# A change to a kernel

A Trainium2 kernel in Tile. Each change is traced through the code before it is run; then its result is given, and at the end why.

## The inputs

From the reference program:

~~~python
D_MODEL = 1024
BATCH = 1
SEQ = 1024
DEPTH = 2
PLE_DIM = 256
HEAD_DIM = 64
DA_HEADS = 4
DA_V = 2 * HEAD_DIM
DA_QK = DA_HEADS * 2 * HEAD_DIM
DA_WIDTH = DA_HEADS * DA_V
MLA_HEADS = 8
MLA_NOPE = 64
MLA_ROPE = 32
MLA_V = 64
MLA_Q_RANK = 256
MLA_KV_RANK = 128
MLA_WIDTH = MLA_HEADS * MLA_V
SW_HEADS = 8
SW_KV_HEADS = 2
SW_GROUP = SW_HEADS // SW_KV_HEADS
SW_WINDOW = 128
SW_WIDTH = SW_HEADS * HEAD_DIM
N_BRANCHES = 3
REL_BUCKETS = 32
REL_MAX_DIST = 128
BIAS_HEADS = DA_HEADS + SW_HEADS
Q_BLOCK = 128
ROPE_THETA = 10000.0
EPS = 1e-6
NEG = -1e30
IN_SIZES = (DA_QK, DA_QK, DA_WIDTH, DA_WIDTH,
            MLA_Q_RANK, MLA_KV_RANK, MLA_ROPE, MLA_WIDTH,
            SW_HEADS * HEAD_DIM, SW_KV_HEADS * HEAD_DIM, SW_KV_HEADS * HEAD_DIM, SW_WIDTH,
            N_BRANCHES * D_MODEL)
IN_TOTAL = sum(IN_SIZES)
kernel_name = "hybrid_diffattn_mla_swa_gated_merge"
_drawn_inputs = setup_inputs
def setup_inputs(seed: int = 0) -> dict:
    key = jax.random.key(seed)
    ks = jax.random.split(key, 24)
    f32 = jnp.float32
    def nrm(k, shape, scale):
        return jax.random.normal(k, shape, f32) * scale
    def gain(k, shape):
        return 1.0 + 0.05 * jax.random.normal(k, shape, f32)
    start = jax.random.randint(ks[2], (BATCH, 1), 0, 4096, dtype=jnp.int32)
    positions = start + jnp.arange(SEQ, dtype=jnp.int32)[None, :]
    return {
        "x": nrm(ks[0], (BATCH, SEQ, D_MODEL), 1.0),
        "p": nrm(ks[1], (DEPTH, BATCH, SEQ, PLE_DIM), 1.0),
        "positions": positions,
        "rel_bias": nrm(ks[3], (REL_BUCKETS, BIAS_HEADS), 0.3),
        "norm_pre": gain(ks[4], (DEPTH, D_MODEL)),
        "norm_post": gain(ks[5], (DEPTH, D_MODEL)),
        "w_in": nrm(ks[6], (DEPTH, D_MODEL, IN_TOTAL), D_MODEL ** -0.5),
        "da_lambda": nrm(ks[7], (DEPTH, 4, HEAD_DIM), 0.1),
        "da_subln": gain(ks[8], (DEPTH, DA_V)),
        "mla_q_norm": gain(ks[9], (DEPTH, MLA_Q_RANK)),
        "mla_w_qb": nrm(ks[10], (DEPTH, MLA_Q_RANK, MLA_HEADS * (MLA_NOPE + MLA_ROPE)), MLA_Q_RANK ** -0.5),
        "mla_kv_norm": gain(ks[11], (DEPTH, MLA_KV_RANK)),
        "mla_w_kvb": nrm(ks[12], (DEPTH, MLA_KV_RANK, MLA_HEADS * (MLA_NOPE + MLA_V)), MLA_KV_RANK ** -0.5),
        "sw_sinks": nrm(ks[13], (DEPTH, SW_HEADS), 0.5),
        "w_br_a": nrm(ks[14], (DEPTH, DA_WIDTH, D_MODEL), DA_WIDTH ** -0.5),
        "w_br_b": nrm(ks[15], (DEPTH, MLA_WIDTH, D_MODEL), MLA_WIDTH ** -0.5),
        "w_br_c": nrm(ks[16], (DEPTH, SW_WIDTH, D_MODEL), SW_WIDTH ** -0.5),
        "w_out": nrm(ks[17], (DEPTH, D_MODEL, D_MODEL), D_MODEL ** -0.5),
        "w_ple_gate": nrm(ks[18], (DEPTH, D_MODEL, D_MODEL), D_MODEL ** -0.5),
        "w_ple_proj": nrm(ks[19], (DEPTH, PLE_DIM, D_MODEL), PLE_DIM ** -0.5),
    }
def setup_inputs(seed=0):
    import zlib
    import numpy as np
    out = dict(_drawn_inputs(seed))
    spreads = {}
    factors = {'mla_q_norm': 6.614, 'mla_kv_norm': 3.902, 'sw_sinks': 8.0}
    for name, (base, spread) in spreads.items():
        noise = np.random.default_rng([zlib.crc32(name.encode()), seed]).standard_normal(out[name].shape)
        drawn = base * np.exp(spread * noise) if base else spread * noise
        out[name] = __import__('jax').numpy.asarray(drawn.astype(out[name].dtype))
    for name, factor in factors.items():
        out[name] = (out[name] * factor).astype(out[name].dtype)
    return out
~~~

## The kernel

This version passes the check below. Parts that the changes do not touch are left out, as marked.

~~~python
import math
from contextlib import ExitStack
import numpy as np
import concourse.bacc as _bacc
import concourse.bass as bass
import concourse.tile as tile
from concourse import mybir
from concourse.bass_utils import run_bass_kernel_spmd
F32 = mybir.dt.float32
F32R = mybir.dt.float32r
I32 = mybir.dt.int32
AF = mybir.ActivationFunctionType
ALU = mybir.AluOpType
AX = mybir.AxisListType
P = 128
S = 1024
D = 1024
DEPTH = 2
KT = D // P
# ... lines 20 to 22 left out
FILL = (3, 2, 2, 1, 1, 5, 3)
BANKS = dict(mm=3, av=1, sc=2, tr=2)
OFF = dict(aq=0, ak=512, av=1024, az=1536, bq=2048, bkv=2304, bkr=2432, bz=2464,
           cq=2976, ck=3488, cv=3616, cz=3744, g=4256)
# ... lines 27 to 47 left out
class Builder:
    def __init__(self, tc, ctx, io):
        self.tc, self.nc, self.ctx, self.io = tc, tc.nc, ctx, io
        self.n = 0
    def uid(self, s):
        self.n += 1
        return f"{s}_{self.n}"
# ... lines 55 to 57 left out
    def copy(self, eng, out, in_, scale=None):
# ... lines 59 to 70 left out
    def split(self, H, L, src, he="a", le="v", scale=None):
        nc = self.nc
        self.copy(he, H, src, scale)
        h = H.bitcast(F32)
        if scale is None:
            (nc.vector if le == "v" else nc.gpsimd).tensor_tensor(L, src, h, ALU.subtract)
        else:
            nc.vector.scalar_tensor_tensor(L, src, scale, h, ALU.mult, ALU.subtract)
    def keep(self, ins):
        return self.tc.keep_in_program_order(ins)
    def mm(self, ps, terms):
        n = len(terms)
        for i, (w, x) in enumerate(terms):
            self.nc.tensor.matmul(ps, w, x, start=i == 0, stop=i == n - 1)
    def setup(self):
        nc, io = self.nc, self.io
        cp = self.pool("const")
        self.cp = cp
        self.big = self.pool("big")
# ... lines 90 to 124 left out
        self.ps = self.pool("psum", space=bass.MemoryType.PSUM)
        self.dr = self.pool("dram", space=bass.MemoryType.DRAM)
        self.xT_d = self.dr.tile([D, S], F32, name="xT_d")
        self.o_d = {(l, b): self.dr.tile([512, S], F32, name=f"o_d{l}{b}")
                    for l in range(DEPTH) for b in "abc"}
        self.g_d = self.dr.tile([3 * D, S], F32, name="g_d")
        self.z_d = {(l, b): self.dr.tile([512, S], F32, name=f"z_d{l}{b}")
# ... lines 132 to 136 left out
        self.vecs = [{"pre": pre[l]} for l in range(DEPTH)]
    def setup_vecs(self):
        nc, io, cp = self.nc, self.io, self.cp
# ... lines 140 to 150 left out
    def setup_lambda(self, tp):
        nc, io = self.nc, self.io
        for l in range(DEPTH):
# ... lines 154 to 160 left out
            sm = tp.tile([P, 2], F32, tag="sm", name=f"sm{l}")
# ... lines 162 to 168 left out
            sub = self.cp.tile([P, 1], F32, name=f"sub{l}")
# ... lines 170 to 240 left out
    def load_raw(self, src, pool=None, bufs=2, tag="w"):
        kt, n = src.shape[0] // P, src.shape[1]
        raw = (pool or self.w).tile([P, kt, n], F32, tag=tag + "r", bufs=bufs, name=self.uid("wr"))
        self.nc.sync.dma_start(raw, src.rearrange("(k p) n -> p k n", p=P))
        return raw
    def load_w(self, src, arr=None, le="v", pool=None, bufs=2, tag="w"):
        pool = pool or self.w
        kt, n = src.shape[0] // P, src.shape[1]
        raw = self.W0.pop(0) if self.W0 else self.load_raw(src, pool, bufs, tag)
        if arr is not None:
            return arr(raw)
        H = pool.tile([P, kt, n], F32R, tag=tag + "H", bufs=bufs, name=self.uid("wH"))
        L = pool.tile([P, kt, n], F32R, tag=tag + "L", bufs=bufs, name=self.uid("wL"))
        with self.tc.high_priority():
            self.split(H, L, raw, he="a", le=le)
        return H, L
    def psum(self, tag):
        return self.ps.tile([P, 512], F32, tag=tag, bufs=BANKS[tag],
                            name=self.uid(tag))
# ... lines 260 to 270 left out
    def unit(self, W, kts, rhs, evac, c0=0, halves=(0, 1), m=P, tag="mm"):
        H, L = W
        for hf in halves:
            ps = self.psum(tag)
            yield from self.group(ps[:m], kts, lambda kt: (H[:, kt, c0:c0 + m], L[:, kt, c0:c0 + m]),
                                  lambda kt: rhs[hf][kt])
            with self.tc.high_priority():
                evac(hf, ps)
            yield
    def big_tiles(self):
        return [[tuple(self.big.tile([P, 512], F32R, tag="big", bufs=32, name=self.uid("big"))
# ... lines 282 to 284 left out
    def later(self, *gens, front=False):
        gens = list(gens)
        if front:
            i = 1 if self.fillers and self.fillers[0] is self.started else 0
            self.fillers[i:i] = gens
        else:
            self.fillers += gens
        return gens
    def fill(self, n):
        while n > 0 and self.fillers:
            self.started = self.fillers[0]
            try:
                next(self.fillers[0])
                n -= 1
            except StopIteration:
                self.fillers.pop(0)
    def drain(self, *gens):
        if self.fillers and self.fillers[0] is self.started and self.started not in gens:
            gens = (self.started, *gens)
        for g in gens:
            for _ in g:
                pass
            if g in self.fillers:
                self.fillers.remove(g)
    @staticmethod
    def by_halves(*units):
        for hf in range(2):
            for u in units:
                for _ in range(5):
                    next(u)
        for u in units:
            next(u, None)
    def weave(self, gen, n):
        for _ in gen:
            self.fill(n)
    def sq_add(self, pool, st, src, eng="g"):
        nc = self.nc
        if st is None:
            acc = pool.tile([P, 512], F32, tag="acc", bufs=2, name=self.uid("acc"))
            nc.scalar.activation(acc, src, AF.Square)
            return acc
        sq = pool.tile([P, 512], F32, tag="sq", bufs=2, name=self.uid("sq"))
        nc.scalar.activation(sq, src, AF.Square)
        (nc.gpsimd if eng == "g" else nc.vector).tensor_tensor(st, st, sq, ALU.add)
        return st
    def rstd(self, pool, acc, n):
        nc = self.nc
        ps = self.psum("tr")
# ... lines 333 to 335 left out
        st = pool.tile([P, 4], F32, tag="rs", bufs=2, name=self.uid("rs"))
        nc.scalar.activation(st, ps[:, 0:4], AF.Sqrt, bias=self.eps, scale=1.0 / n)
        nc.vector.reciprocal(st, st)
        dg = pool.tile([P, 4, P], F32, tag="dg", bufs=1, name=self.uid("dg"))
        rs = self.psum("tr")
        for t in range(4):
            nc.vector.tensor_scalar(dg[:, t], self.ident, st[:, t:t + 1], None, ALU.mult)
# ... lines 343 to 345 left out
    def norm_split(self, pool, x, w, rs, H, L, he="a", le="v"):
# ... lines 347 to 349 left out
        self.split(H, L, m, he, le)
    def entry(self):
        nc = self.nc
        w = self.vecs[0]["pre"]
        self.hT = self.big_tiles()
        pl = self.pe
        for hf in range(2):
            xs = self.x0[hf * 4:hf * 4 + 4]
            for x in xs:
                sq = pl.tile([P, D], F32, tag="xsq", bufs=1, name=self.uid("xsq"))
                st = pl.tile([P, 2], F32, tag="xst", bufs=4, name=self.uid("xst"))
                nc.scalar.activation(sq, x, AF.Square, accum_out=st[:, 0:1])
                nc.scalar.activation(st[:, 0:1], st[:, 0:1], AF.Sqrt, bias=self.eps, scale=1.0 / D)
                nc.vector.reciprocal(st[:, 1:2], st[:, 0:1])
                nc.vector.tensor_scalar(x, x, st[:, 1:2], None, ALU.mult)
            for kt in range(KT):
                ps = self.psum("sc" if kt % 2 else "tr")
# ... lines 367 to 369 left out
                H, L = self.hT[hf][kt]
                wk = w[:, kt:kt + 1]
                nc.scalar.activation(H, ps, AF.Copy, scale=wk)
                nc.vector.scalar_tensor_tensor(L, ps, wk, H.bitcast(F32), ALU.mult, ALU.subtract)
    def z_unit(self, l, b, j):
        W = self.load_w(self.win(l, OFF[b + "z"] + j * P))
        def evac(hf, ps):
            st = self.zp.tile([P, 512], F32, tag="zs", bufs=2, name=self.uid("zs"))
            self.copy("a", st, ps)
            self.nc.sync.dma_start(
                self.z_d[l, b][j * P:(j + 1) * P, hf * 512:(hf + 1) * 512], st)
        yield from self.unit(W, KT, self.hT, evac)
    def g_unit(self, l, bi, j):
        W = self.load_w(self.win(l, OFF["g"] + bi * D + j * P))
        def evac(hf, ps):
            st = self.zp.tile([P, 512], F32, tag="zs", bufs=2, name=self.uid("zs"))
            self.copy("a", st, ps)
            r0 = bi * D + j * P
            self.nc.sync.dma_start(self.g_d[r0:r0 + P, hf * 512:(hf + 1) * 512], st)
        yield from self.unit(W, KT, self.hT, evac)
    def stack_q(self, pool, l, c, tiles):
        W = self.load_w(self.win(l, c))
# ... lines 392 to 407 stand in the diff
        def evac(hf, ps):
            vT = pool.tile([P, 512], F32, tag="vT", bufs=1, name=self.uid("vT"))
            self.copy("a", vT, ps)
            tr = self.psum("tr")
            for t in range(4):
                self.nc.tensor.transpose(tr[:, t * P:(t + 1) * P], vT[:, t * P:(t + 1) * P], self.ident)
            put(hf, tr.rearrange("p (t d) -> p t d", t=4))
        yield from self.unit(W, KT, self.hT, evac)
    def put_rows(self, pool, l, b, R):
        n = R.shape[1]
        tr = self.psum("tr")
        self.nc.tensor.transpose(tr[:n, 0:P], R, self.ident)
# ... lines 420 to 422 left out
    def wt_tiles(self, pool, bufs=2):
        return tuple(pool.tile([P, 512], F32R, tag=t, bufs=bufs, name=self.uid(t)) for t in ("wtH", "wtL"))
    def diag_tiles(self, pool):
        self.diag = [tuple(pool.tile([P, 512], F32R, name=self.uid("wd")) for _ in range(2))
                     for _ in range(2)]
# ... lines 428 to 430 left out
    def sw(self, l):
        nc = self.nc
        with ExitStack() as ctx:
            pl = self.pool("sw", ctx)
            sink = pl.tile([P, 8], F32, name=self.uid("sink"))
            nc.gpsimd.dma_start(sink, self.io["sw_sinks"][l:l + 1, :].to_broadcast([P, 8]))
            bias = pl.tile([P, 8, 256], F32, name=self.uid("swb"))
            nc.gpsimd.dma_start(bias, self.bias_ap(4, 8))
            pe = self.pool("swe", ctx, side="right")
            kA = [pe.tile([P, S], F32R, name=self.uid("kA")) for _ in range(2)]
            qs = [pe.tile([P, S], F32R, name=self.uid("q")) for _ in range(2)]
            kB = [pl.tile([P, S], F32R, name=self.uid("kB")) for _ in range(2)]
            qs += [pl.tile([P, S], F32R, name=self.uid("q")) for _ in range(6)]
            Vp = pl.tile([P, 2, 2, 4, P], F32R, name=self.uid("Vp"))
            self.sums = pl.tile([P, 8, 8], F32, name=self.uid("sums"))
            R = pl.tile([P, 8, 8], F32, name=self.uid("R"))
            def put(hf, tr):
# ... lines 448 to 454 stand in the diff
            rest = self.later(self.stack_q(pl, l, OFF["cq"] + 2 * P, qs[4:6]),
                              self.stack_q(pl, l, OFF["cq"] + 3 * P, qs[6:8]), front=True)
            late = None
            for g in range(2):
                if g == 1:
                    self.drain(*rest)
                    if not l:
                        self.setup_vecs()
                        self.setup_lambda(pl)
                        self.setup_trig(pl)
                for i in range(8):
                    t = self.sw_tile(l, pl, g, i, bias, sink, qs, kA[g], kB[g], Vp)
                    next(t)
                    self.fill(FILL[0])
                    if late:
                        next(late, None)
                    late = t
            self.fill(FILL[0])
            next(late, None)
            nc.vector.reciprocal(R, self.sums)
            self.put_rows(pl, l, "c", R.rearrange("p h i -> p (h i)"))
            self.fill(FILL[5])
    def sw_tile(self, l, pl, g, i, bias, sink, qs, kA, kB, Vp):
        nc = self.nc
        v = self.vecs[l]
        k0 = 0 if i else P
# ... lines 481 to 492 stand in the diff
            pss.append(ps)
        sk = sink[:, g * 4:g * 4 + 4]
        st = pl.tile([P, 3, 4], F32, tag="st", bufs=4, name=self.uid("st"))
        nm, sm, es = st[:, 0], st[:, 1], st[:, 2]
        nc.vector.tensor_tensor(mx, mx, sk, ALU.max)
        nc.vector.tensor_scalar(nm, mx, -1.0, None, ALU.mult)
        nc.vector.tensor_tensor(es, sk, mx, ALU.subtract)
        nc.scalar.activation(es, es, AF.Exp)
        e = pl.tile([P, 4, 256], F32, tag="e", bufs=3, name=self.uid("e"))
        for h in range(4):
            nc.scalar.activation(e[:, h, k0:], pss[h // 2][:, h % 2, k0:], AF.Exp,
                                 bias=nm[:, h:h + 1], accum_out=sm[:, h:h + 1])
        nc.vector.tensor_tensor(self.sums[:, g * 4:g * 4 + 4, i], sm, es, ALU.add)
        yield
        terms = []
        for kk in range(nk):
            tr = self.psum("tr")
            for h in range(4):
                self.nc.tensor.transpose(tr[:, h * P:(h + 1) * P], e[:, h, k0 + kk * P:k0 + (kk + 1) * P],
                                    self.ident)
            H, L = self.wt_tiles(pl, 3)
            self.split(H, L, tr)
# ... lines 515 to 517 left out
        av = self.psum("sc" if i % 2 else "av")
        self.mm(av, terms)
        o = self.fold_halves(pl, av, 512)
        nc.sync.dma_start(
            self.o_d[l, "c"][g * 256:(g + 1) * 256, i * P:(i + 1) * P].rearrange("(h d) q -> d h q", d=64),
            o.rearrange("p (h q) -> p h q", h=4))
    def fold_halves(self, pl, av, n):
        lo = self.zp.tile([64, n], F32, tag="o", bufs=2, name=self.uid("lo"))
        self.copy("a", lo, av[64:128, :n])
        self.nc.vector.tensor_tensor(lo, av[0:64, :n], lo, ALU.add)
        return lo
# ... lines 529 to 538 left out
    def rows(self, pl, n, terms, near, sums):
        nc = self.nc
        ch = self.chunks(n)
        st = pl.tile([P, 2], F32, tag="st", bufs=8, name=self.uid("st"))
        pss = []
        for c, (k0, w) in enumerate(ch):
            ps = self.psum("sc")
            self.mm(ps[:, :w], [(q, k[:, k0:k0 + w]) for q, k in terms])
            near(ps, k0, w)
            nc.vector.tensor_reduce(st[:, c:c + 1], ps[:, :w], AX.X, ALU.max, negate=len(ch) == 1)
            pss.append(ps)
        if len(ch) == 2:
            nc.vector.tensor_reduce(st[:, 0:1], st[:, 0:2], AX.X, ALU.max, negate=True)
        e = pl.tile([P, S], F32, tag="e", bufs=4, name=self.uid("e"))
        for c, (k0, w) in enumerate(ch):
# ... lines 554 to 559 stand in the diff
        av = self.av = self.psum("av")
        self.square_sums(av)
        def add(last):
            for i, (w, x) in enumerate(terms):
                self.nc.tensor.matmul(av[:, 0:256], w, x, start=self.first and not i,
                            stop=last and i == len(terms) - 1)
            self.first = self.first and not terms
            terms.clear()
        self.first = True
        for kp in range(b + 1):
            tr = self.psum("tr")
            if kp == b:
                self.diag.reverse()
            H, L = self.diag[0] if kp == b else self.wt_tiles(pl)
# ... lines 574 to 580 left out
            self.split(H[:, z:], L[:, z:], tr[:, z:])
# ... lines 582 to 585 left out
            yield
# ... lines 587 to 594 left out
            self.squares = None
    def da(self, l):
        nc = self.nc
        v = self.vecs[l]
        with ExitStack() as ctx:
            pl = self.pool("da", ctx)
            bias = pl.tile([P, 4, 256], F32, name=self.uid("dab"))
            nc.sync.dma_start(bias, self.bias_ap(0, 4))
            heads = []
            self.diag_tiles(pl)
            s0 = pl.tile([P, 4, 8], F32, name=self.uid("s0"))
            ms = pl.tile([P, 4, 8], F32, name=self.uid("ms"))
# ... lines 607 to 622 stand in the diff
                self.weave(g, 1)
            late = iter(())
            for h in range(4):
                nxt = []
                for b in range(4):
                    late = self.da_block(l, pl, h, b, heads[h], bias, late)
                    if not b and h < 3:
                        nxt = self.later(*prep(h + 1), front=True)
                self.drain(*nxt)
            self.weave(late, FILL[1])
            self.square_sums(self.psum("av"))
            f = lambda t: t.rearrange("p h i -> p (h i)")
# ... lines 635 to 638 left out
            nc.scalar.activation(ms, ms, AF.Sqrt, bias=self.eps, scale=1.0 / P)
            nc.vector.reciprocal(ms, ms)
            nc.vector.tensor_tensor(ms, ms, s0, ALU.mult)
            self.put_rows(pl, l, "a", ms)
            self.fill(FILL[6])
    def da_block(self, l, pl, h, b, t, bias, late):
        nc = self.nc
        nlam = self.vecs[l]["nlam"]
        ws = []
        for i in (2 * b, 2 * b + 1):
            n = (i + 1) * P
            es = []
            def near(ps, k0, w):
                a = max(n - 256, k0)
                if a < k0 + w:
# ... lines 654 to 666 stand in the diff
                nc.vector.tensor_tensor(s0, sm[:, 0:1], sm[:, 1:2], ALU.add)
                nc.vector.tensor_tensor(sm[:, 2:3], sm[:, 2:3], sm[:, 3:4], ALU.add)
            else:
                nc.gpsimd.tensor_copy(s0, sm[:, 0:1])
            nc.vector.reciprocal(sm[:, 4:5], sm[:, 2:3])
            nc.vector.scalar_tensor_tensor(sm[:, 5:6], sm[:, 4:5], nlam, s0, ALU.mult, ALU.mult)
            nc.vector.scalar_tensor_tensor(
                e0[:, :n], e1[:, :n], sm[:, 5:6], e0[:, :n], ALU.mult, ALU.add)
            ws.append(e0)
            next(late, None)
            self.fill(FILL[1])
        self.weave(late, FILL[2])
        def vterms(kt, H, L):
            return [(t["VH"][:, kt], H), (t["VH"][:, kt], L), (t["VL"][:, kt], H)]
        def rest():
            yield from self.weighted(pl, ws, b, vterms)
# ... lines 683 to 688 left out
            nc.sync.dma_start(self.o_d[l, "a"][h * P:(h + 1) * P, b * 256:(b + 1) * 256], o)
        return rest()
    def mla(self, l):
        nc, io = self.nc, self.io
        v = self.vecs[l]
        with ExitStack() as ctx:
            pl = self.pool("mla", ctx)
            kH = [pl.tile([P, S], F32R, name=self.uid("kH")) for _ in range(2)]
            kL = [pl.tile([P, S], F32R, name=self.uid("kL")) for _ in range(2)]
            cq = [[tuple(pl.tile([P, 512], F32R, name=self.uid("cq")) for _ in range(2))
                   for _ in range(2)] for _ in range(2)]
            ckv = [[tuple(pl.tile([P, 512], F32R, name=self.uid("ckv")) for _ in range(2))]
                   for _ in range(2)]
            tq = pl.tile([P, S], F32, name=self.uid("tq"))
# ... lines 703 to 706 left out
            with ExitStack() as c2:
                self.mla_entry(l, self.pool("mlan", c2), kH, kL, cq, ckv)
# ... lines 709 to 711 left out
            sums = pl.tile([P, 8, 8, 2], F32, name=self.uid("sums"))
            nc.gpsimd.memset(sums, 0.0)
            self.sums = sums
            def prep(h):
                def arr(raw):
                    H = self.w.tile([P, 2, P], F32R, tag="wH", bufs=2, name=self.uid("wH"))
                    L = self.w.tile([P, 2, P], F32R, tag="wL", bufs=2, name=self.uid("wL"))
                    with self.tc.high_priority():
                        for d0, s0, n in ((0, 0, 96), (96, 80, 16), (112, 64, 16)):
                            self.split(H[:, :, d0:d0 + n], L[:, :, d0:d0 + n], raw[:, :, s0:s0 + n])
                    return H, L
                W = self.load_w(io["mla_w_qb"][l][:, h * 96:(h + 1) * 96], arr)
                qH, qL = (pq.tile([P, S], F32R, tag=t, bufs=2, name=self.uid(t)) for t in ("qH", "qL"))
                def evac_q(hf, ps):
                    sl = slice(hf * 512, hf * 512 + 512)
                    m = pq.tile([P, 512], F32, tag="m", bufs=1, name=self.uid("m"))
                    nc.vector.tensor_tensor(m, ps, tq[:, sl], ALU.mult)
                    self.split(qH[:, sl], qL[:, sl], m)
                yield from self.unit(W, 2, cq, evac_q)
                heads.setdefault(h, {})["q"] = qH, qL
            def prep_kv(h):
                u = h % 2
                vp = pl.tile([P, 8, P], F32R, tag="vp", bufs=2, name=self.uid("vp"))
                def evac_kv(hf, ps):
                    sl = slice(hf * 512, hf * 512 + 512)
                    vT = pl.tile([P, 512], F32, tag="vT", name=self.uid("vT"))
                    self.copy("a", vT, ps)
                    self.split(kH[u][0:64, sl], kL[u][0:64, sl], vT[0:64], le="g")
                    tr = self.psum("tr")
# ... lines 741 to 743 left out
                    t4 = slice(hf * 4, hf * 4 + 4)
                    self.split(vp[:, t4, 0:64], vp[:, t4, 64:128],
                               tr[:, 0:256].rearrange("p (t d) -> p t d", t=4))
                W = self.load_w(io["mla_w_kvb"][l][:, h * P:(h + 1) * P])
                yield from self.unit(W, 1, ckv, evac_kv)
                heads.setdefault(h, {}).update(k=(kH[u], kL[u]), vp=vp)
            self.weave(prep(0), 2)
            self.weave(prep_kv(0), 2)
            late = iter(())
            for h in range(8):
                nxt = []
                for b in range(4):
                    late = self.mla_block(l, pl, h, b, late=late, **heads[h])
                    if b == 1 and h < 7:
                        nxt += self.later(prep(h + 1), front=True)
                    if b == 2 and h < 7:
                        nxt += self.later(prep_kv(h + 1), front=True)
                self.drain(*nxt)
            self.weave(late, FILL[3])
            R = pl.tile([P, 8, 8], F32, name=self.uid("R"))
            nc.vector.tensor_tensor(R, sums[:, :, :, 0], sums[:, :, :, 1], ALU.add)
            nc.vector.reciprocal(R, R)
            self.put_rows(pl, l, "b", R.rearrange("p h i -> p (h i)"))
    def mla_entry(self, l, p2, kH, kL, cq, ckv):
        nc = self.nc
        v = self.vecs[l]
        N = 416
        WH = p2.tile([P, KT, N], F32R, name=self.uid("WH"))
        WL = p2.tile([P, KT, N], F32R, name=self.uid("WL"))
        for c in range(4):
            sl = slice(2 * c, 2 * c + 2)
            raw = self.w.tile([P, 2, N], F32, tag="wr", bufs=2, name=self.uid("wr"))
            nc.sync.dma_start(
                raw, self.io["w_in"][l][c * 256:(c + 1) * 256, OFF["bq"]:OFF["bq"] + N]
                .rearrange("(k p) n -> p k n", p=P))
            self.split(WH[:, sl], WL[:, sl], raw)
        for hf in range(2):
            raws = []
            st = p2.tile([P, 2, 4], F32, tag="st", bufs=2, name=self.uid("st"))
            for t in range(4):
                ps = self.psum("mm")
                sl = slice(t * P, (t + 1) * P)
                self.weave(self.group(ps[:, :N], KT,
                                      lambda kt: tuple(x[:, sl] for x in self.hT[hf][kt]),
                                      lambda kt: (WH[:, kt], WL[:, kt])), 1)
                r = p2.tile([P, 512], F32, tag="raw", bufs=5, name=self.uid("raw"))
                nc.vector.tensor_copy(r[:, :N], ps[:, :N])
                sq = p2.tile([P, 256], F32, tag="sq", bufs=2, name=self.uid("sq"))
                nc.scalar.activation(sq, ps[:, 0:256], AF.Square, accum_out=st[:, 0, t:t + 1])
                nc.scalar.activation(sq[:, 0:P], ps[:, 256:384], AF.Square, accum_out=st[:, 1, t:t + 1])
# ... lines 794 to 803 left out
                raws.append(r)
            for a, n in ((0, 256.0), (1, 128.0)):
                nc.scalar.activation(st[:, a], st[:, a], AF.Sqrt, bias=self.eps, scale=1.0 / n)
            nc.vector.reciprocal(st, st)
            for t in range(4):
                for a, sl in ((0, slice(0, 256)), (1, slice(256, 384))):
                    nc.vector.tensor_scalar(raws[t][:, sl], raws[t][:, sl], st[:, a, t:t + 1], None, ALU.mult)
            for j in range(4):
                tr = self.psum("tr")
                for t in range(4):
                    self.nc.tensor.transpose(tr[:, t * P:(t + 1) * P], raws[t][:, j * P:(j + 1) * P], self.ident)
                if j < 3:
                    H, L = cq[hf][j] if j < 2 else ckv[hf][0]
                    w = v["qn"][:, j:j + 1] if j < 2 else v["kvn"]
                    nc.scalar.activation(H, tr, AF.Copy, scale=w)
                    nc.vector.scalar_tensor_tensor(L, tr, w, H.bitcast(F32), ALU.mult, ALU.subtract)
                else:
                    sl = slice(hf * 512, hf * 512 + 512)
                    for u in range(2):
                        self.split(kH[u][64:128, sl], kL[u][64:128, sl], tr[64:128])
    def mla_block(self, l, pl, h, b, q, k, vp, late):
        nc = self.nc
        ws = []
        for i in (2 * b, 2 * b + 1):
            n = (i + 1) * P
            def near(ps, k0, w):
                if k0 + w == n:
                    nc.vector.tensor_tensor(ps[:, w - P:w], ps[:, w - P:w], self.cmask, ALU.add)
            qH, qL = (x[:, i * P:(i + 1) * P] for x in q)
            ws.append(self.rows(pl, n, [(qH, k[0]), (qH, k[1]), (qL, k[0])], near,
                                self.sums[:, h, i]))
            next(late, None)
            self.fill(FILL[3])
        self.weave(late, FILL[4])
        def vterms(kt, H, L):
            return [(vp[:, kt], H), (vp[:, kt], L)]
        def rest():
            yield from self.weighted(pl, ws, b, vterms)
            o = self.fold_halves(pl, self.av, 256)
            nc.sync.dma_start(self.o_d[l, "b"][h * 64:(h + 1) * 64, b * 256:(b + 1) * 256], o)
# ... lines 844 to 904 stand in the diff
                            nc.vector.tensor_tensor(yy, ps, sh, ALU.mult)
                            return
                        nc.vector.tensor_tensor(sh, ps, sh, ALU.mult)
                        if b == "b":
                            nc.gpsimd.tensor_tensor(yy, sh, yy, ALU.add)
                        else:
                            nc.vector.tensor_tensor(yy, sh, yy, ALU.add)
# ... lines 912 to 949 stand in the diff
        with ExitStack() as ctx:
            pl = self.pool("tail", ctx)
            pT = [[tuple(pl.tile([P, 512], F32R, name=self.uid("pT")) for _ in range(2))
                   for _ in range(2)] for _ in range(2)]
            def load_p(hf):
                pt = pl.tile([P, 4, PLE], F32, tag="pt", name=self.uid("pt"))
                nc.sync.dma_start(
                    pt, io["p"][l, 0, hf * 512:(hf + 1) * 512, :].rearrange("(t p) d -> p t d", p=P))
                for kt in range(2):
                    tr = self.psum("tr")
                    for t in range(4):
                        self.nc.tensor.transpose(tr[:, t * P:(t + 1) * P], pt[:, t, kt * P:(kt + 1) * P],
                                            self.ident)
                    self.split(*pT[hf][kt], tr)
            xn = [[pl.tile([P, 512], F32, name=self.uid("xn")) for _ in range(KT)] for _ in range(2)]
# ... lines 965 to 967 left out
            for hf in range(2):
                acc, xs = None, []
                if not l:
                    for t in range(4):
                        x = px.tile([P, D], F32, tag="x", bufs=4, name=self.uid("x"))
                        r0 = (hf * 4 + t) * P
                        nc.sync.dma_start(x, io["x"][0, r0:r0 + P, :])
                        xs.append(x)
                for j in range(KT):
                    W = self.load_w(io["w_out"][l][:, j * P:(j + 1) * P], le="v")
                    def evac(h_, ps):
                        nonlocal acc
                        nc.vector.tensor_copy(xn[hf][j], ps)
                        acc = self.sq_add(pl, acc, ps, "v" if j == KT - 1 else "g")
                    self.drain(self.unit(W, KT, self.yT, evac, halves=(hf,)))
                    if j == KT - 1:
                        load_p(hf)
                rs = self.rstd(pl, acc, D)
                for j in range(KT):
# ... lines 987 to 990 left out
                    else:
                        xo = self.psum("tr")
# ... lines 993 to 998 left out
                    self.split(*xnT[hf][j], x, le="g")
            c2.close()
# ... lines 1001 to 1004 left out
            def put_out(hf, j):
                for t in range(4):
                    tr = self.psum("tr")
# ... lines 1008 to 1013 left out
                    nc.sync.dma_start(io["out"][r0:r0 + P, j * P:(j + 4) * P], ot)
                    yield
            for hf in range(2):
                acc = None
                for j in range(KT):
                    if j % 4 == 0:
                        Wp = self.load_w(io["w_ple_proj"][l][:, j * P:(j + 4) * P], pool=pl, tag="p", bufs=1)
                    W = self.load_w(io["w_ple_gate"][l][:, j * P:(j + 1) * P], le="v")
                    x = xn[hf][j]
                    sg = pl.tile([P, 512], F32, tag="sg", bufs=2, name=self.uid("sg"))
                    def evac_p(h_, ps):
                        self.pp = ps
                    def evac_g(h_, ps):
                        nc.scalar.activation(sg, ps, AF.Sigmoid)
                    self.drain(self.unit(W, KT, xnT, evac_g, halves=(hf,)))
                    for _ in done:
                        pass
                    self.drain(self.unit(Wp, 2, pT, evac_p, c0=(j % 4) * P, halves=(hf,), tag="sc"))
                    end = j == KT - 1
                    nc.vector.tensor_tensor(sg, sg, self.pp, ALU.mult)
                    (nc.vector if end else nc.gpsimd).tensor_tensor(x, x, sg, ALU.add)
# ... lines 1035 to 1039 left out
                if not last:
                    rs = self.rstd(pl, acc, D)
                    for kt in range(KT):
                        self.norm_split(pl, xn[hf][kt], self.vecs[l + 1]["pre"][:, kt:kt + 1], rs,
                                        *self.hT[hf][kt], le="g" if kt % 2 else "v")
            for _ in done:
                pass
    def build(self):
        self.setup()
        self.fillers, self.started, self.squares = [], None, None
# ... lines 1050 to 1053 left out
        for l in range(DEPTH):
# ... lines 1055 to 1059 left out
            if self.fillers:
                self.drain(self.fillers[0])
            self.drain(*zs)
# ... lines 1063 to 1070 left out
def kernel(**inputs):
# ... lines 1072 to 1074 left out
    io = {n: nc.dram_tensor(n, a.shape, mybir.dt.from_np(a.dtype), kind="ExternalInput").ap()
          for n, a in arrays.items()}
    io["out"] = nc.dram_tensor("out_0_dram", (S, D), F32, kind="ExternalOutput").ap()
# ... lines 1078 to 1081 left out
~~~

## The check

Each version is built for the chip and then run in the instruction-level simulator with its race detector on. The run must end, and the outputs must be finite and agree with the reference within bounds. A version can fail by a data race, a semaphore race, a deadlock, NaN or inf, wrong values, a read of memory that it has not written, or a refusal by the build. The simulator fills memory that was never written with NaN and refuses most reads of bytes that still belong to an earlier tile. Tile gives a tile its slot at its first write; tiles of one tag take their slots in the order in which the code first writes them, while other ready work may be reordered; a deadlock over slots is found when the kernel is built.

## Change 1, to the kernel above

~~~diff
--- before.py
+++ after.py
@@ -392,16 +392,19 @@
         def evac(hf, ps):
             sl = slice(hf * 512, hf * 512 + 512)
             for m in range(2):
-                self.split(tiles[m][0:64, sl], tiles[m][64:128, sl], ps[m * 64:m * 64 + 64], scale=0.125)
+                a, b = slice(m * 64, m * 64 + 64), slice(64 - m * 64, 128 - m * 64)
+                self.split(tiles[m][a, sl], tiles[m][b, sl], ps[a], scale=0.125)
         yield from self.unit(W, KT, self.hT, evac)
-    def stack_k(self, pool, l, c, tiles, swapped):
+    def stack_k(self, pool, l, c, tiles, low, both=False):
         W = self.load_w(self.win(l, c))
         def evac(hf, ps):
             sl = slice(hf * 512, hf * 512 + 512)
             for m in range(2):
-                self.split(tiles[m][0:64, sl], tiles[m][64:128, sl], ps[m * 64:m * 64 + 64])
-                self.nc.sync.dma_start(swapped[m][0:64, sl].bitcast(F32), tiles[m][64:128, sl].bitcast(F32))
-                self.nc.sync.dma_start(swapped[m][64:128, sl].bitcast(F32), tiles[m][0:64, sl].bitcast(F32))
+                a, b = slice(m * 64, m * 64 + 64), slice(64 - m * 64, 128 - m * 64)
+                lo = low[m] if both else low
+                self.split(tiles[m][a, sl], lo[a, sl], ps[a])
+                for t in (tiles[m], lo) if both else (tiles[m],):
+                    self.nc.sync.dma_start(t[b, sl].bitcast(F32), t[a, sl].bitcast(F32))
         yield from self.unit(W, KT, self.hT, evac)
     def v_unit(self, pool, l, c, put):
         W = self.load_w(self.win(l, c))
@@ -448,7 +451,7 @@
                 for g in range(2):
                     self.split(Vp[:, g, hf, :, 0:64], Vp[:, g, hf, :, 64:128],
                                tr[:, :, g * 64:(g + 1) * 64])
-            self.by_halves(self.stack_k(pl, l, OFF["ck"], kA, kB),
+            self.by_halves(self.stack_k(pl, l, OFF["ck"], kA, kB, both=True),
                            self.stack_q(pl, l, OFF["cq"], qs[0:2]))
             self.drain(self.stack_q(pl, l, OFF["cq"] + P, qs[2:4]))
             self.drain(self.v_unit(pl, l, OFF["cv"], put))
@@ -481,12 +484,15 @@
         w = 256 - k0
         nk = w // P
         pss, mx = [], pl.tile([P, 4], F32, tag="mx", bufs=4, name=self.uid("mx"))
+        pair = [self.psum("sc").rearrange("p (h k) -> p h k", h=2) for c in range(2)]
+        sl = slice((i - 1) * P + k0, (i + 1) * P)
+        for x in range(2):
+            hs = [(c, (x + c) % 2) for c in range(2)]
+            self.two([pair[c][:, hh, k0:] for c, hh in hs],
+                     [qs[g * 4 + c * 2 + hh][:, i * P:(i + 1) * P] for c, hh in hs],
+                     [kA[:, sl]] * 2, kB[:, sl], [hh for _, hh in hs])
         for c in range(2):
-            ps = self.psum("sc").rearrange("p (h k) -> p h k", h=2)
-            for hh in range(2):
-                q = qs[g * 4 + c * 2 + hh][:, i * P:(i + 1) * P]
-                sl = slice((i - 1) * P + k0, (i + 1) * P)
-                self.mm(ps[:, hh, k0:], [(q, kA[:, sl]), (q, kB[:, sl])])
+            ps = pair[c]
             h0 = g * 4 + c * 2
             nc.vector.tensor_tensor(ps[:, :, k0:], ps[:, :, k0:], bias[:, h0:h0 + 2, k0:], ALU.add)
             nc.vector.tensor_reduce(mx[:, 2 * c:2 * c + 2], ps[:, :, k0:], AX.X, ALU.max)
@@ -554,6 +560,44 @@
             nc.scalar.activation(e[:, k0:k0 + w], pss[c][:, :w], AF.Exp, bias=st[:, 0:1],
                                  accum_out=sums[:, c:c + 1])
         return e
+    def two(self, pss, qs, ks, low, at=(0, 1)):
+        nc = self.nc
+        for ps, q, k in zip(pss, qs, ks):
+            nc.tensor.matmul(ps, q, k, start=True, stop=False)
+        for ps, q, m in zip(pss, qs, at):
+            a = slice(m * 64, m * 64 + 64)
+            nc.tensor.matmul(ps, q[a], low[a], start=False, stop=True)
+    def two_rows(self, pl, n, qs, kA, kL, near, sums):
+        nc = self.nc
+        ch = [(0, n)]
+        if n > 512:
+            b = max(n - 512, 256)
+            ch = [(0, n - b), (n - b, b)]
+        w = ch[0][1]
+        pss = [[self.psum("sc")] for _ in range(2)]
+        sts = [pl.tile([P, 2], F32, tag="st", bufs=8, name=self.uid("st")) for _ in range(2)]
+        self.two([p[0][:, :w] for p in pss], qs, [x[:, :w] for x in kA], kL[:, :w])
+        for m in range(2):
+            near(pss[m][0], 0, w)
+            nc.vector.tensor_reduce(sts[m][:, 0:1], pss[m][0][:, :w], AX.X, ALU.max, negate=len(ch) == 1)
+        for m in range(2):
+            st = sts[m]
+            if len(ch) == 2:
+                k0, w1 = ch[1]
+                ps = self.psum("sc")
+                a = slice(m * 64, m * 64 + 64)
+                self.mm(ps[:, :w1], [(qs[m], kA[m][:, k0:n]), (qs[m][a], kL[a, k0:n])])
+                near(ps, k0, w1)
+                nc.vector.tensor_reduce(st[:, 1:2], ps[:, :w1], AX.X, ALU.max)
+                nc.vector.tensor_reduce(st[:, 0:1], st[:, 0:2], AX.X, ALU.max, negate=True)
+                pss[m].append(ps)
+            e = pl.tile([P, S], F32, tag="e", bufs=4, name=self.uid("e"))
+            for c, (k0, w) in enumerate(ch):
+                nc.scalar.activation(e[:, k0:k0 + w], pss[m][c][:, :w], AF.Exp, bias=st[:, 0:1],
+                                     accum_out=sums[m][:, c:c + 1])
+            pss[m], ps, out = None, None, [e]
+            del e
+            yield out.pop()
     def weighted(self, pl, ws, b, vterms):
         nc = self.nc
         terms = []
@@ -607,16 +651,17 @@
             self.s0, self.ms = s0, ms
             def prep(h):
                 t = {}
-                for nm in ("q", "kA", "kB"):
+                for nm in ("q", "kA"):
                     t[nm] = [pl.tile([P, S], F32R, tag=f"{nm}{m}", bufs=2, name=self.uid(nm))
                              for m in range(2)]
+                t["kL"] = pl.tile([P, S], F32R, tag="kL", bufs=2, name=self.uid("kL"))
                 for nm in ("VH", "VL"):
                     t[nm] = pl.tile([P, 8, P], F32R, tag=nm, bufs=2, name=self.uid(nm))
                 def put(hf, tr):
                     sl = slice(hf * 4, hf * 4 + 4)
                     self.split(t["VH"][:, sl], t["VL"][:, sl], tr)
                 heads.append(t)
-                return (self.stack_k(pl, l, OFF["ak"] + h * P, t["kA"], t["kB"]),
+                return (self.stack_k(pl, l, OFF["ak"] + h * P, t["kA"], t["kL"]),
                         self.stack_q(pl, l, OFF["aq"] + h * P, t["q"]),
                         self.v_unit(pl, l, OFF["av"] + h * P, put))
             for g in prep(0):
@@ -654,13 +699,13 @@
                     nc.vector.tensor_tensor(ps[:, a - k0:w], ps[:, a - k0:w],
                                             bias[:, h, a - n + 256:k0 + w - n + 256], ALU.add)
             sm = pl.tile([P, 6], F32, tag="sm", bufs=4, name=self.uid("sm"))
-            for m in range(2):
-                q = t["q"][m][:, i * P:(i + 1) * P]
-                es.append(self.rows(pl, n, [(q, t["kA"][m]), (q, t["kB"][m])], near,
-                                    sm[:, 2 * m:2 * m + 2]))
-                if not m:
-                    next(late, None)
-                    self.fill(FILL[2])
+            two = self.two_rows(pl, n, [x[:, i * P:(i + 1) * P] for x in t["q"]], t["kA"], t["kL"],
+                                near, [sm[:, 0:2], sm[:, 2:4]])
+            es.append(next(two))
+            next(late, None)
+            self.fill(FILL[2])
+            es.append(next(two))
+            two.close()
             e0, e1 = es
             s0 = self.s0[:, h, i:i + 1]
             if n > 512:
@@ -844,61 +889,31 @@
         return rest()
     def merge(self, l):
         nc, io = self.nc, self.io
+        v = self.vecs[l]
         with ExitStack() as ctx:
             pl = self.pool("merge", ctx)
             y = [[pl.tile([P, 512], F32, name=self.uid("y")) for _ in range(KT)] for _ in range(2)]
-            og, begun = {}, []
-            order = [(b, hf, j) for b in "abc" for hf in range(2) for j in range(4)]
-            blocks = [(b, j) for b in "abc" for j in range(0, KT, 2)]
-            def tiles(b):
+            while self.fillers:
+                self.drain(self.fillers[0])
+            for bi, b in enumerate("abc"):
                 if b == "b":
-                    og[b] = [[tuple(self.big.tile([P, 512], F32R, tag="big", bufs=32, name=self.uid("og"))
-                                    for _ in range(2)) for _ in range(4)] for _ in range(2)]
+                    og = [[tuple(self.big.tile([P, 512], F32R, tag="big", bufs=32, name=self.uid("og"))
+                                 for _ in range(2)) for _ in range(4)] for _ in range(2)]
                 else:
-                    og[b] = [[tuple(pl.tile([P, 512], F32R, tag=t, bufs=8, name=self.uid(t))
-                                    for t in ("oH", "oL")) for _ in range(4)] for _ in range(2)]
-            def begin():
-                if order:
-                    begun.append(self.gated(l, pl, *order.pop(0), og, tiles))
-                    next(begun[-1])
-            def finish(n):
-                for _ in range(n):
-                    if begun:
-                        for _ in begun.pop(0):
-                            pass
-                    begin()
-            def load():
-                if blocks:
-                    b, j = blocks.pop(0)
-                    return self.load_raw(io["w_br_" + b][l][:, j * P:(j + 2) * P])
-            def split(raw):
-                if raw is None:
-                    return
-                W = tuple(self.w.tile([P, 4, 256], F32R, tag=t, bufs=2, name=self.uid(t)) for t in ("wH", "wL"))
-                with self.tc.high_priority():
-                    self.split(*W, raw)
-                return W
-            finish(2)
-            n = len(self.fillers)
-            for k in range(n):
-                finish(8 * (k + 1) // n - 8 * k // n)
-                if k == n - 1:
-                    next(self.fillers[0])
-                    raw = load()
-                self.drain(self.fillers[0])
-            W = split(raw)
-            for bi, b in enumerate("abc"):
+                    og = [[tuple(pl.tile([P, 512], F32R, tag=t, bufs=8, name=self.uid(t))
+                                 for t in ("oH", "oL")) for _ in range(4)] for _ in range(2)]
+                for hf in range(2):
+                    for j in range(4):
+                        self.gated(l, pl, b, hf, j, og[hf][j])
                 if b == "c":
                     self.yT = self.big_tiles()
                 for j in range(KT):
+                    if j % 2 == 0:
+                        W = self.load_w(io["w_br_" + b][l][:, j * P:(j + 2) * P])
                     r0 = bi * D + j * P
                     s = pl.tile([P, S], F32, tag="sig", bufs=4, name=self.uid("sig"))
                     nc.sync.dma_start(s, self.g_d[r0:r0 + P, :])
                     nc.scalar.activation(s, s, AF.Sigmoid)
-                    if j % 2 == 0:
-                        raw = load()
-                    else:
-                        nxt = split(raw)
                     def evac(hf, ps):
                         yy, sh = y[hf][j], s[:, hf * 512:(hf + 1) * 512]
                         if b == "a":
@@ -912,38 +927,29 @@
                             self.split(*self.yT[hf][j], yy)
                     for hf in range(2):
                         tag = ("mm", "sc", "mm", "tr", "mm", "sc", "tr")[(16 * bi + 2 * j + hf) % 7]
-                        self.drain(self.unit(W, 4, og[b], evac, c0=(j % 2) * P, halves=(hf,), tag=tag))
-                    if j % 2:
-                        W = nxt
-                    finish((2, 1, 1, 1, 1, 1, 1, 0)[j])
-    def gated(self, l, pl, b, hf, j, og, tiles):
+                        self.drain(self.unit(W, 4, og, evac, c0=(j % 2) * P, halves=(hf,), tag=tag))
+    def gated(self, l, pl, b, hf, j, out):
         nc = self.nc
         src = (slice(j * P, (j + 1) * P), slice(hf * 512, (hf + 1) * 512))
-        o, z, rb, sg = (pl.tile([P, 512], F32, tag=t, bufs=3, name=self.uid(t))
-                        for t in ("o", "z", "rb", "sg"))
+        o = pl.tile([P, 512], F32, tag="o", bufs=3, name=self.uid("o"))
+        z = pl.tile([P, 512], F32, tag="z", bufs=3, name=self.uid("z"))
+        nc.sync.dma_start(o, self.o_d[l, b][src])
+        nc.sync.dma_start(z, self.z_d[l, b][src])
+        rb = pl.tile([P, 512], F32, tag="rb", bufs=3, name=self.uid("rb"))
         rd, ns = self.r_d[l, b], 1 if b == "a" else 2
-        nc.sync.dma_start(o, self.o_d[l, b][src])
         for a in range(ns):
             nc.sync.dma_start(
                 rb[a * P // ns:(a + 1) * P // ns],
                 rd[j * ns + a:j * ns + a + 1, src[1]].to_broadcast([P // ns, 512]))
-        nc.sync.dma_start(z, self.z_d[l, b][src])
+        sg = pl.tile([P, 512], F32, tag="sg", bufs=3, name=self.uid("sg"))
         nc.scalar.activation(sg, z, AF.Sigmoid)
-        if b != "c":
-            nc.gpsimd.tensor_tensor(z, sg, z, ALU.mult)
-        if b != "a":
+        nc.gpsimd.tensor_tensor(sg, sg, z, ALU.mult)
+        if b == "a":
+            nc.vector.scalar_tensor_tensor(o, o, self.vecs[l]["sub"], rb, ALU.mult, ALU.mult)
+        else:
             nc.gpsimd.tensor_tensor(o, o, rb, ALU.mult)
-        yield
-        if b not in og:
-            tiles(b)
-        if b == "a":
-            self.keep(nc.vector.scalar_tensor_tensor(o, o, self.vecs[l]["sub"], rb, ALU.mult, ALU.mult))
-            nc.vector.tensor_tensor(o, o, z, ALU.mult)
-        else:
-            self.keep(nc.vector.tensor_tensor(o, o, z, ALU.mult))
-            if b == "c":
-                nc.vector.tensor_tensor(o, o, sg, ALU.mult)
-        self.split(*og[b][hf][j], o)
+        nc.vector.tensor_tensor(o, o, sg, ALU.mult)
+        self.split(*out, o)
     def tail(self, l):
         nc, io = self.nc, self.io
         v = self.vecs[l]
~~~

### Trace

1. Hunks in order.
 - `stack_q`: the split's H and L go to partition halves `a` and `b`, chosen by m.
 - `stack_k`: H goes to rows `a` of `tiles[m]`, L to rows `a` of `lo`; DMAs copy `t[a]` to `t[b]`.
 - `sw`: the call gains `both=True`.
 - `sw_tile`: two "sc" tiles are taken first, and four score groups are issued through `two`.
 - New `two` and `two_rows`: tags "sc", "st" (8), "e" (4).
 - `da` prep: the `kB0`/`kB1` pair becomes one `kL`.
 - `da_block`: two `rows` calls become one generator.
 - `merge`/`gated`: software pipelining removed; weights come through `load_w`; z, o, rb, sg keep bufs=3.

2. Query layout. For m=0, a=0:64 and b=64:128, so the tile holds [qH; qL]. For m=1, a=64:128 and b=0:64, so it holds [qL; qH]. The split with scale runs `scalar_tensor_tensor(L, src, scale, h, ...)`: src is PSUM rows a, h is SBUF rows a, output is rows b. There is one PSUM tensor input and one SBUF input, so the pairing is legal. Every row and both halves of S are written.

3. Key layout. After the DMAs `tiles[m]` holds [kH; kH]. For `both=False`, `kL` rows 0:64 hold the low part of m=0 and rows 64:128 that of m=1, which is exactly what `low[a]` reads. For `both=True`, `low[m]` is filled on both halves, and `kB[:, sl][a]` finds L for either parity. The product is qH·kH + qL·kH from the full matmul and qH·kL from the 64-row one. Do the DMAs race the split? They read rows a and write rows b of tracked tiles, and Tile inserts those waits. The arithmetic closes.

4. `sw_tile`. For x=0, `hs=[(0,0),(1,1)]`; for x=1, `hs=[(0,1),(1,0)]`. The query index g*4+c*2+hh has parity hh, which is its m in `stack_q`, and `at` is that hh. Could two row tiles meet in one bank? The 64-row matmuls of one call go to pair[0] and pair[1], which are separate banks. Between row 0 into pair[0] (x=0) and row 64 into pair[0] (x=1) stand the full-array matmuls of x=1. Could `start=True` of x=1 clear an unfinished group? The Trainium skill's page on PSUM says the clear covers bits over the whole bank and not data; the earlier group in each bank has already stopped. This closes.

5. Slots in `sw_tile`. The two "sc" tiles are consumed by this tile's bias add, max and exp, none of which needs another "sc". The late `av` for odd i is first written after the next tile's pair, whose readers do not depend on that `av`. No cycle here.

6. `two_rows` at n ≤ 512 (i=0..3). `ch=[(0,n)]`; `pss=[[ps0],[ps1]]` are two "sc" tiles, and `BANKS` gives sc=2. `two` writes both. The maximum of each is taken with `negate=True`. For m=0 no second chunk exists, the exp reads ps0 and it is released; m=1 is alike after the yield. For n=128, w=128. This trip completes.

7. `two_rows` at n=640 (i=4, first in da_block b=2). b = max(128, 256) = 256, so `ch=[(0,384),(384,256)]`. `self.two(...)` writes ps0 and ps1 over 384 columns, which takes both "sc" slots. Then `near` and `tensor_reduce` put the first maxima into `sts[m][:, 0:1]`, not negated. For m=0 the code next runs `ps = self.psum("sc")`, a third "sc" tile, first written by `self.mm(ps[:, :w1], ...)`. Does a slot come free for it?

8. Who frees ps0? Its last reader is the exp for c=0, `nc.scalar.activation(e[:, k0:k0 + w], pss[m][c][:, :w], AF.Exp, bias=st[:, 0:1], ...)`. Its bias is the result of `tensor_reduce(st[:, 0:1], st[:, 0:2], ...)`, which reads `st[:, 1:2]`, the maximum of the third tile. So ps0 is released only after the third tile has been written, and the third tile needs a slot first.

9. Who frees ps1? Its exp comes in the m=1 trip, whose bias waits on the fourth "sc" tile, and that one comes after the third in tag order. So ps1 cannot be released ahead of the third either. Could the third reuse another tag's bank? `psum` uses `tag=tag, bufs=BANKS[tag]`, and 3+1+2+2 = 8 banks already fill PSUM; the diff does not touch `BANKS`. Could dropping references help? `pss[m], ps, out = None, None, [e]` runs after the exps, and a slot is released only after all accessors of its tile. The cycle is third tile → slot of ps0 or ps1 → exp → bias → third tile. It does not depend on scheduling order.

10. The replaced `rows` held at most two "sc" tiles for one m: chunk 0 and chunk 1, then both exps. That fits two slots, so the count in step 7 is new: three tiles live at once.

11. i=7, n=1024: b=512, `ch=[(0,512),(512,512)]`, the same three live tiles. i=5 and i=6 are alike, so every head of each layer meets it.

12. Other da places. Tag "st" has 8 slots and takes two per call; "e" has 4, as in `rows`. `kL` replaces a pair, so space shrinks. `es` gets both generator results before `e0, e1 = es`. The new 64-row operands start at partition 0 or 64, tile positions that the skill's TensorE page allows. No operand refusal appears ahead of the deadlock.

13. `merge`. Fillers are drained before "b" takes 16 "big" slots, so `hT` has no reader left. `yT` takes 32 only in the "c" evacuations, after the "b" matmuls. W is loaded at even j and used for j and j+1. `gated` writes o, z, rb and sg before their reads; `rb` covers both 64-row parts for ns=2. The product o·sub·rb·(sigmoid·z) is unchanged up to order. No fault found here.

14. Weighing: layouts, sums and row tiles hold. The one fault is the third "sc" tile in `two_rows` for n > 512, certain on any schedule and found as the kernel is built. The forecast is a deadlock over PSUM slots.

Verdict before the run: it deadlocks (chance of passing: 3 in 100).

### Result

The version deadlocked.

~~~text
DeadlockException: Deadlock detected!
Tile sc_477_2638 (needed by I-2639, InstMatmult from kernel.py::84) is waiting for a slot of tag 'sc' of pool 'psum_15' (bufs=2); all of that tag's slots are held by sc_473_2628, sc_474_2629.
Tile vT_537_2991 (needed by I-2992, InstTensorCopy from kernel.py::62) is waiting for a slot of tag 'vT' of pool 'da_370' (bufs=1); all of that tag's slots are held by vT_534_2957.
Tile kA_574_3163 (needed by I-3271, InstTensorCopy from kernel.py::62) is waiting for a slot of tag 'kA0' of pool 'da_370' (bufs=2); all of that tag's slots are held by kA_380_2022, kA_444_2506.
Tile mm_629_3404 (needed by I-3405, InstMatmult from kernel.py::268) is waiting for a slot of tag 'mm' of pool 'psum_15' (bufs=3); all of that tag's slots are held by mm_536_2966, mm_594_3225, mm_602_3277.
Tile wH_681_3699 (needed by I-3701, InstTensorCopy from kernel.py::62) is waiting for a slot of tag 'wH' of pool 'w_3' (bufs=2); all of that tag's slots are held by wH_627_3400, wH_662_3597.
Tile wr_757_4067 (needed by I-4068, InstDMACopy from kernel.py::244) is waiting for a slot of tag 'wr' of pool 'w_3' (bufs=2); all of that tag's slots are held by wr_680_3697, wr_722_3888.
If the tiles on a line above must be live at the same time, raise bufs= for their tag or give some of them another tag.
  line 1084, in kernel: with tile.TileContext(nc) as tc:
~~~

## Trying a fix

Steps 7 to 9 found this fault. I-2639 at line 84, the matmul of `mm`, needs `sc_477`, while `sc_473` and `sc_474` are the two chunk-0 tiles. The repair must supply a bank outside "sc" for chunk 1; "mm" has three, of which a suspended filler holds one.

~~~diff
--- before.py
+++ after.py
@@ -585,5 +585,5 @@
             if len(ch) == 2:
                 k0, w1 = ch[1]
-                ps = self.psum("sc")
+                ps = self.psum("mm")
                 a = slice(m * 64, m * 64 + 64)
                 self.mm(ps[:, :w1], [(qs[m], kA[m][:, k0:n]), (qs[m][a], kL[a, k0:n])])
~~~

"sc" now carries only the two chunk-0 tiles, and each chunk-1 tile is read by its exp before the generator yields. In "mm" that tile and the one of a suspended filler make two of three slots, and the total stays at eight banks. A unit left out of print that holds more "mm" tiles would upset the count. The remaining risk is a fault hidden behind the deadlock, in the row-tile matmuls, the DMAs or `merge`; the trace found none there. Chance of passing: 82 in 100.

The patched version failed with a data race.

~~~text
PsumBankConflict: PSUM bank conflict (core 0): PE WRITE(sc_124_671) and the earlier PE WRITE(sc_124_671) both use PSUM bank 2, partitions 0-31, and nothing orders them: the earlier instruction is PE instruction #263 and engine PE is only synchronized with PE instructions through #232. PSUM collision: two Tensor Engine matmuls from different row tiles (stationary operands at SBUF partitions 0 and 64, tiling mode 64x128) write the same PSUM bank quadrant (partitions 0-127 and 0-127) without ordering. The PE array runs different row tiles of one tiling mode concurrently; on trn2 this is NRT error 1004 (PSUM_COLLISION) at 4 or more fp32 columns per matmul and silently wrong sums at 1-2 columns. Order the two with a semaphore wait, or put them on different banks. (neuron-cc's scheduler fences such pairs, in a pass concourse does not run; Tile serializes the accesses to each PSUM bank.)
[cut]
~~~

### A second try, on top of the first

The slot deadlock is gone; a race that it hid now shows. The message, cut at its end, names `sc_124_671`, bank 2: writes from partitions 0 and 64, synchronized only through #232, not #263. In `sw_tile`, `hs` is `[(0,0),(1,1)]`, then `[(0,1),(1,0)]`, so `pair[c]` gets `q[0:64]` for one head and `q[64:128]` for the other. Step 4 took the full-array matmuls between them as the order; the detector credits them with none. Changed line: `hs`. The repair must give each row tile its own bank: bank m takes heads m and m+2 of the group, with bias, maximum and exp following. Full-height low matmuls would discard the 64-row form. `two_rows` already uses one row tile per bank.

~~~diff
--- before.py
+++ after.py
@@ -487,14 +487,14 @@
         pair = [self.psum("sc").rearrange("p (h k) -> p h k", h=2) for c in range(2)]
         sl = slice((i - 1) * P + k0, (i + 1) * P)
-        for x in range(2):
-            hs = [(c, (x + c) % 2) for c in range(2)]
-            self.two([pair[c][:, hh, k0:] for c, hh in hs],
-                     [qs[g * 4 + c * 2 + hh][:, i * P:(i + 1) * P] for c, hh in hs],
-                     [kA[:, sl]] * 2, kB[:, sl], [hh for _, hh in hs])
         for c in range(2):
-            ps = pair[c]
-            h0 = g * 4 + c * 2
-            nc.vector.tensor_tensor(ps[:, :, k0:], ps[:, :, k0:], bias[:, h0:h0 + 2, k0:], ALU.add)
-            nc.vector.tensor_reduce(mx[:, 2 * c:2 * c + 2], ps[:, :, k0:], AX.X, ALU.max)
+            self.two([pair[m][:, c, k0:] for m in range(2)],
+                     [qs[g * 4 + c * 2 + m][:, i * P:(i + 1) * P] for m in range(2)],
+                     [kA[:, sl]] * 2, kB[:, sl])
+        bv = bias.rearrange("p (c m) k -> p m c k", m=2)
+        mv = mx.rearrange("p (c m) -> p m c", m=2)
+        for m in range(2):
+            ps = pair[m]
+            nc.vector.tensor_tensor(ps[:, :, k0:], ps[:, :, k0:], bv[:, m, g * 2:g * 2 + 2, k0:], ALU.add)
+            nc.vector.tensor_reduce(mv[:, m], ps[:, :, k0:], AX.X, ALU.max)
             pss.append(ps)
         sk = sink[:, g * 4:g * 4 + 4]
@@ -507,5 +507,5 @@
         e = pl.tile([P, 4, 256], F32, tag="e", bufs=3, name=self.uid("e"))
         for h in range(4):
-            nc.scalar.activation(e[:, h, k0:], pss[h // 2][:, h % 2, k0:], AF.Exp,
+            nc.scalar.activation(e[:, h, k0:], pss[h % 2][:, h // 2, k0:], AF.Exp,
                                  bias=nm[:, h:h + 1], accum_out=sm[:, h:h + 1])
         nc.vector.tensor_tensor(self.sums[:, g * 4:g * 4 + 4, i], sm, es, ALU.add)
~~~

Every 64-row matmul into `pair[m]` now starts at partition 64m, so no bank sees two row tiles before its readers release it. Heads stay matched: head 2c+m reads `pss[m][:, c]`, bias column 4g+2c+m and `mx` column 2c+m. Slots and banks are unchanged. The new risks are the permuted views, which step by two heads, and a later fault in `da` or `merge` that the run had not reached. Chance of passing: 80 in 100.

The patched version passed the check.

The run confirms both repairs together: "mm" takes the second chunk, and each row tile in `sw_tile` keeps its own bank. It does not prove the choice of "mm" over "tr", and the patched version was not run on a chip. The patch cures both faults: the 64-row matmuls of a call still go to separate banks, and the diffs write no explicit wait. It gives up one "mm" slot to the second chunk while that tile is live. The two tries say "must" too strictly: finishing both chunks of m=0 before `ps1` is written would also break the slot cycle, though it gives up the pairing in `two`, and the message allows a semaphore wait in place of separate banks.

## Why change 1 failed

The first rule comes from the deadlock message: a tile waits when all `bufs` slots of its tag are held. The old `rows` handled one m at a time, two "sc" tiles at most, so both exps could always finish.

The second rule comes from the race message and from the Trainium skill's page on PSUM: different row tiles must not write one bank at the same time, and software has to order them. Tile gives two TensorE accesses to one bank of one tile queue order only. The old score matmuls of `sw_tile` all used 128 rows, so no bank could receive two row tiles.

On a chip. The build stops while the instructions are being ordered, so no program exists and nothing reaches a chip.

The trace in hindsight. Steps 7 to 9 decided the deadlock, and their counts hold: 640 splits into 384 and 256, and `BANKS` sums to 3+1+2+2 = 8. Step 4 closed too early. It saw both row tiles reach `pair[0]` and took the full-array matmuls between them as order, which the second run refused; step 14 repeated that row tiles hold, and so wrongly called the third "sc" tile the one fault. Its has_written argument is a separate matter and does not order row tiles. The patched version passed, which also bears out the layouts of steps 2 and 3 and the merge of step 13.

To carry over. When two loops that shared a PSUM tag are interleaved, count the tiles live when each new one is first written against that tag's `bufs`, and check whether any holder's last reader depends on the tile that is waiting. When a matmul is cut to part of the rows, list the row tiles of one tiling mode that write each bank quadrant, and give each its own bank, or a wait or an explicit drain between them; queue order is not enough.
